# A change to a kernel

A Trainium2 kernel in raw Bass. Each change is traced through the code before it is run; then its result is given, and at the end why.

## The inputs

From the reference program:

~~~python
D_MODEL = 1024
BATCH = 1
SEQ = 512
DEPTH = 1
CHUNK = 64
Q_BLOCK = 128
ROPE_THETA = 10000.0
EPS = 1e-6
GN_EPS = 1e-5
NEG_BIG = -1e30
A_HEADS = 8
A_HEAD_DIM = 64
IDX_HEADS = 8
IDX_DIM = 64
TOPK_MAX = 256
A_WIDTH = A_HEADS * A_HEAD_DIM
R_HEADS = 4
R_QK_DIM = 128
R_V_DIM = 256
R_WIDTH = R_HEADS * R_V_DIM
D_FF = 2816
PLE_DIM = 256
IN_SPLITS = (
    A_HEADS * A_HEAD_DIM,
    A_HEAD_DIM,
    A_HEAD_DIM,
    IDX_HEADS * IDX_DIM,
    IDX_DIM,
    IDX_HEADS,
    R_HEADS * R_QK_DIM,
    R_HEADS * R_QK_DIM,
    R_HEADS * R_V_DIM,
    R_HEADS * R_V_DIM,
    D_MODEL,
    D_MODEL,
)
IN_WIDTH = sum(IN_SPLITS)
N_MIXERS = 4
NORM_EPS = 1e-6
GLA_HEADS = 4
GLA_DK = D_MODEL // 2
GLA_DV = D_MODEL
GLA_RANK = 16
GLA_TAU = 16.0
GLA_CHUNK = 64
GLA_IN = 2 * GLA_DK + 2 * GLA_DV + GLA_RANK
RWKV_HEAD = 64
RWKV_HEADS = D_MODEL // RWKV_HEAD
RWKV_DECAY_RANK = 64
RWKV_A_RANK = 64
RWKV_GATE_RANK = 128
RWKV_GN_EPS = 64e-5
RWKV_SHIFT_MIXES = 6
SB_HEADS = 16
def setup_inputs(seed=0):
    out = dict(first_inputs(seed))
    for name, value in second_inputs(seed + 1).items():
        if name != "x":
            out[name + "_2"] = value
    return out
def setup_inputs(seed=0):
    import zlib
    import numpy as np
    out = dict(_drawn_inputs(seed))
    spreads = {}
    factors = {'ffn1_norm': 3.48,
     'ret_gn': 4.979,
     'ffn2_norm': 3.613,
     'ple_norm': 31.231,
     'l0_gla_out_norm_2': 5.097,
     'l0_norm2_2': 4.155,
     'l0_ffn_conv_b_2': 4.284,
     'final_norm_2': 8.376}
    for name, (base, spread) in spreads.items():
        noise = np.random.default_rng([zlib.crc32(name.encode()), seed]).standard_normal(out[name].shape)
        drawn = base * np.exp(spread * noise) if base else spread * noise
        out[name] = jnp.asarray(drawn.astype(out[name].dtype))
    for name, factor in factors.items():
        out[name] = (out[name] * factor).astype(out[name].dtype)
    return out
~~~

## The kernel

This version passes the check below. Parts that the changes do not touch are left out, as marked.

~~~python
from contextlib import ExitStack
import numpy as np
import concourse.bass as bass
from concourse import mybir
F32 = mybir.dt.float32
F32R = mybir.dt.float32r
I32 = mybir.dt.int32
ALU = mybir.AluOpType
ACT = mybir.ActivationFunctionType
AX_X = mybir.AxisListType.X
P = 128
S = 512
NT = S // P
D = 1024
KD = D // P
FF = 2816
KF = FF // P
CHUNK = 64
TOPK = min(256, S // 4)
TOPK_STEPS = 8
A_HEADS, A_DIM = 8, 64
AVW = A_DIM + A_HEADS
R_HEADS, R_QK, R_V = 4, 128, 256
G_HEADS, G_DK, G_DV, G_RANK, G_TAU = 4, 128, 256, 16, 16.0
# ... lines 25 to 29 left out
RING = 4
BANKS = 4
SLAB = 8 * P
# ... lines 33 to 43 left out
NCOLS = sum(n for _, n in VECTORS)
C_ID, C_MASK, C_INV_A, C_INV_R, C_SGN_A, C_SGN_R, NCONST = 0, P, P + CHUNK, P + CHUNK + 1, P + CHUNK + 2, P + CHUNK + 3, P + CHUNK + 4
# ... lines 46 to 110 left out
        self.first = {}
    def up(self, name):
        self.first[name] = (self.slabs, self.tiles)
# ... lines 114 to 119 left out
        self.first[name] = (self.slabs, self.tiles)
# ... lines 121 to 130 left out
        self.first[name] = (self.slabs, self.tiles)
# ... lines 132 to 139 left out
def layer_program(nc, A, out):
# ... lines 141 to 151 left out
    with ExitStack() as ctx:
        def sb(name, shape, dt=F32, on=ctx):
            return on.enter_context(nc.sbuf_tensor(name, shape, dt))
        def sem(name):
            return ctx.enter_context(nc.semaphore(name))
        w_raw = sb("w_raw", [P, RING, SLAB])
        w_hi = sb("w_hi", [P, RING, SLAB], F32R)
        w_lo = sb("w_lo", [P, RING, SLAB], F32R)
        h = sb("h", [P, KD, S])
        u_hi = sb("u_hi", [P, KD, S], F32R)
        u_lo = sb("u_lo", [P, KD, S], F32R)
        tmp = sb("tmp", [P, 6, S])
        side = sb("side", [P, 2, S])
        ssum = sb("ssum", [P, S])
        rstd = sb("rstd", [P, S])
        ones = sb("ones", [P, P])
        cols = sb("cols", [P, NCOLS])
        consts = sb("consts", [P, NCONST])
# ... lines 170 to 172 left out
        gate_t, up_t, sq = tmp[:, 0:2, :], tmp[:, 2:4, :], tmp[:, 4:6, :]
# ... lines 174 to 211 left out
        with ExitStack() as region:
# ... lines 213 to 215 left out
            with ExitStack() as inner:
                proj = sb("proj", [P, KD, S], F32, inner)
                p_raw = sb("p_raw", [P, 2, S], F32, inner)
                p_hi = sb("p_hi", [P, 2, S], F32R, inner)
                p_lo = sb("p_lo", [P, 2, S], F32R, inner)
# ... lines 221 to 231 left out
        acc = ctx.enter_context(nc.psum_tensor("acc", [P, BANKS, S], F32))
        aux = ctx.enter_context(nc.psum_tensor("aux", [P, 4, S], F32))
        tok_ms, tok_out = aux[:, 0, 16:24], aux[:, 0, 32:40]
        raw_loaded = [sem(f"raw_loaded{i}") for i in range(RING)]
        x_loaded = [sem(f"x_loaded{i}") for i in range(KD)]
        vec_loaded = sem("vec_loaded")
        consts_loaded = sem("consts_loaded")
# ... lines 239 to 243 left out
        hi_ready = sem("hi_ready")
        lo_ready = sem("lo_ready")
        slab_used = sem("slab_used")
        tile_done = sem("tile_done")
        tile_freed = sem("tile_freed")
        u_hi_ready = sem("u_hi_ready")
        u_ready = sem("u_ready")
        sq_ready = sem("sq_ready")
        sq_added = sem("sq_added")
# ... lines 253 to 255 left out
        rstd_spread = sem("rstd_spread")
# ... lines 257 to 263 left out
        hid_ready = sem("hid_ready")
# ... lines 265 to 300 left out
        plain_copied = sem("plain_copied")
# ... lines 302 to 308 left out
        gke_ready = sem("gke_ready")
        gs_done = sem("gs_done")
        gsc_ready = sem("gsc_ready")
        gkv_done = sem("gkv_done")
        gst_ready = sem("gst_ready")
        go_sq = sem("go_sq")
        gon_ready = sem("gon_ready")
# ... lines 316 to 322 stand in the diff
        for s in MIX:
            if s[0] == "rlo":
                split_steps += [(s, 0), (s, 1)]
            elif s[0] in ("attend", "mg"):
                split_steps += [(s, 0)]
        split_steps += [(("gt", c), 0) for c in range(KD)]
        made_steps = [s for s in split_steps if s[0][0] != "attend"]
# ... lines 330 to 334 left out
        for s in attend_steps:
            pt_base[s] = sum(2 * (t[1] + 1) for t in attend_steps[:attend_steps.index(s)])
        FFNS = 3
        def nth(steps, step):
            return steps.index(step)
# ... lines 340 to 358 left out
        def blk(b):
            return slice(b * P, (b + 1) * P)
# ... lines 361 to 364 left out
        def _(sp):
            def load(n, src):
                if n >= RING:
                    sp.wait_ge(lo_ready, n - RING + 1)
                sp.dma_start(w_raw[:, n % RING, 0:plan.width[n]], src).then_inc(raw_loaded[n % RING], 16)
            def load_up(name, w, first=0):
                n0 = plan.first[name][0]
                with sp.Fori(first // RING, 2 * KF // RING) as i:
                    for j in range(RING):
                        sp.wait_ge(lo_ready, i * RING + (n0 + j - RING + 1))
                        sp.dma_start(w_raw[:, (n0 + j) % RING, :], w[i * RING + j]).then_inc(raw_loaded[(n0 + j) % RING], 16)
            def load_down(name, w):
                n0 = plan.first[name][0]
                with sp.Fori(0, 2) as i:
                    for j in range(4 * DOWN_SLABS):
                        width, at = plan.width[n0 + j], (j % DOWN_SLABS) * SLAB
# ... lines 381 to 395 stand in the diff
            mix_end = plan.first["up2"][0]
            loaded = [mix0]
            def load_mix(upto):
                while loaded[0] < min(upto, mix_end):
                    n = loaded[0]
                    load(n, A["w_avw"] if n == avw else A["w_mix"][n - mix0 - (n > avw)])
                    loaded[0] += 1
            load_mix(mix0 + 3)
            sp.wait_ge(tile_done, plan.first["mix"][1])
            sp.dma_start(dec[:, :], A["decay"][0]).then_inc(dec_loaded, 16)
            for step in MIX:
                n, t = plan.first[step]
                load_mix(n + 6)
                if step[0] in ROPE:
                    z = nth(rope_steps, step)
                    half = 64 if step[0] in ("rq", "rk") else 32
                    sp.wait_ge(tile_freed, t + 1)
                    for g in range(P // half):
                        to, of = g * half, (g ^ 1) * half
                        sp.dma_start(up_t[to:to + half, z % 2, :], gate_t[of:of + half, z % 2, :]).then_inc(swapped[z % 2], 16)
                if step == ("rot", "kk"):
                    sp.wait_ge(rope_ready, 1)
                    for rows in (slice(0, 64), slice(64, 128)):
                        sp.dma_start(ikd[rows, :], wts[0:64, 0:S]).then_inc(keys_copied, 16)
                        sp.dma_start(akd[rows, :], wts[64:128, 0:S]).then_inc(keys_copied, 16)
                if step[0] == "ry" and step[1] + 1 < R_HEADS:
                    sp.wait_ge(rw_ready, NT * (step[1] + 1))
                    sp.dma_start(dec[:, :], A["decay"][step[1] + 1]).then_inc(dec_loaded, 16)
# ... lines 424 to 428 left out
            sp.wait_ge(tile_done, plan.first["ple"][1])
            sp.dma_start(p_raw[:, :, :], A["pT"]).then_inc(ple_loaded, 16)
# ... lines 431 to 440 left out
            for c in range(KD):
                sp.wait_ge(out_ready, c + 1)
                sp.dma_start(out[c], h[:, c, :]).then_inc(out_stored, 16)
            sp.wait_ge(out_stored, 16 * KD)
        @block.gpsimd
        def _(pool):
# ... lines 447 to 449 left out
            def lo_part(slot, width, count):
                pool.wait_ge(hi_ready, count)
                pool.tensor_tensor(w_lo[:, slot, 0:width], w_raw[:, slot, 0:width], w_hi[:, slot, 0:width].bitcast(F32),
                                   ALU.subtract).then_inc(lo_ready, 1)
            def lo_run(n0, n1):
                rounds = (n1 - n0) // RING
                if rounds:
                    with pool.Fori(0, rounds) as i:
                        for j in range(RING):
                            lo_part((n0 + j) % RING, SLAB, i * RING + (n0 + j + 1))
                for n in range(n0 + rounds * RING, n1):
                    lo_part(n % RING, SLAB, n + 1)
            def lo_down(n0):
                with pool.Fori(0, 2) as i:
                    for j in range(4 * DOWN_SLABS):
                        lo_part((n0 + j) % RING, plan.width[n0 + j], i * (4 * DOWN_SLABS) + (n0 + j + 1))
            def rotate(of):
# ... lines 467 to 473 left out
                    pool.wait_ge(rs_done, NT * of[1])
                if kind == "aq":
                    pool.wait_ge(idx_scored, A_HEADS * len(index_units))
                pool.tensor_tensor(dst, x, cos, ALU.mult)
                pool.wait_ge(swapped[z % 2], 16 * sum(2 if s[0] in ("rq", "rk") else 4 for s in rope_steps[z % 2:z + 1:2]))
                pool.tensor_tensor(y, y, sin, ALU.mult).then_inc(rotated, 1)
                pool.wait_ge(rotated, z + 1)
                pool.tensor_tensor(dst, dst, y, ALU.add).then_inc(rope_ready, 1)
            def at(name):
                return plan.first[name][0]
            lo_run(0, at("down1"))
            lo_down(at("down1"))
            n = at("mix")
            for step in MIX:
                slabs = PROJECTS.get(step[0], (0, 0))[0]
                while n < plan.first[step][0] + slabs + RING and n < at("up2"):
                    lo_part(n % RING, plan.width[n], n + 1)
                    n += 1
                if step[0] == "rv":
                    for i in range(2):
                        pool.wait_ge(mean_ready, 2 * step[1] + i + 1)
                        part, mean = rv[:, step[1] % 2, 2 * i:2 * i + 2, :], v_mean[:, 4 * (step[1] % 2) + 2 * i:4 * (step[1] % 2) + 2 * i + 2]
                        pool.tensor_tensor(part, part, mean.unsqueeze(2).to_broadcast([P, 2, R_V]), ALU.add).then_inc(rv_ready, 1)
                if step[0] == "rlo":
                    for half in range(2):
                        pool.wait_ge(split_hi, nth(split_steps, (step, half)) + 1)
                        c = 2 * step[1] + half
                        pool.tensor_tensor(yr_lo[:, c, :], y_sq[:, half, :], yr_hi[:, c, :].bitcast(F32), ALU.subtract).then_inc(yr_ready, 1)
# ... lines 502 to 510 left out
        def _(act):
            done = [0]
            def hi_part(slot, width, count, used):
# ... lines 514 to 516 left out
                act.activation(w_hi[:, slot, 0:width], w_raw[:, slot, 0:width], ACT.Copy).then_inc(hi_ready, 1)
            def split_slabs(upto):
                while done[0] < min(upto, N):
                    n = done[0]
                    used = None
                    if n >= RING:
                        kind, count = plan.release[n - RING]
                        used = (tile_done if kind == "tile" else slab_used, count)
                    hi_part(n % RING, plan.width[n], load_count(n), used)
                    done[0] += 1
            def norm_chunk(k, c, gain, tile=None):
                if tile is not None:
                    act.wait_ge(tile_freed, tile + 1)
                if gain is not None:
                    act.activation(u_hi[:, c, :], h[:, c, :], ACT.Copy, scale=gain).then_inc(u_hi_ready, 1)
                e = SQ[k] + c
                if e >= 2:
                    act.wait_ge(sq_added, e - 1)
                act.activation(sq[:, e % 2, :], h[:, c, :], ACT.Square).then_inc(sq_ready, 1)
            def root_tok(stat):
                act.wait_ge(stat_done, stat)
                act.activation(tok_root[:, 0:NT], aux[:, 0, 0:NT], ACT.Sqrt, bias=eps[:, 0:1], scale=1.0 / D).then_inc(root_ready, 1)
            def root(k):
                act.wait_ge(stat_done, k + 1)
                act.activation(sq[:, 1, :], aux[:, 0, :], ACT.Sqrt, bias=eps[:, 0:1], scale=1.0 / D).then_inc(root_ready, 1)
            def ffn_up(f, name):
                n0, t0 = plan.first[name]
# ... lines 544 to 561 left out
            def conv_up(f, name):
                n0, t0 = plan.first[name]
                def conv_col(vector, i2, p, part):
                    return cols[:, bass.ds(i2 + (COL[vector] + part * KF + p), 1)]
                def last_tap(part, dst, i2, p):
                    act.wait_ge(tile_freed, i2 * 2 + (t0 + 2 * p + part + 1))
                    act.activation(dst, (z_gate, z_up)[part][:, 2:2 + S], ACT.Identity, scale=conv_col("conv_w2", i2, p, part),
                                   bias=conv_col("conv_b", i2, p, part)).then_inc(conv_tap, 1)
                def hidden_hi(i2, p):
                    act.wait_ge(prod_ready, i2 + (f * KF + p + 1))
                    act.activation(hid_hi[:, i2 + p, :], conv_v, ACT.Copy).then_inc(prod_hi, 1)
# ... lines 573 to 583 left out
                pair(0, 0, lambda: split_slabs(n0 + RING + 1), lambda: split_slabs(n0 + RING + 2), True)
                rounds = KF // 2 - 1
                with act.Fori(0, rounds) as i:
                    for p in (1, 2):
                        def ahead(j):
                            n = n0 + RING + j
                            hi_part(n % RING, SLAB, i * 16 + load_count(n), (tile_done, i * 4 + (t0 + j + 1)))
                        pair(i * 2, p, lambda: ahead(2 * p), lambda: ahead(2 * p + 1))
                done[0] = n0 + RING + 2 * (2 * rounds + 1)
                pair(0, KF - 1, lambda: split_slabs(n0 + RING + 2 * KF - 1), lambda: split_slabs(n0 + RING + 2 * KF))
                hidden_hi(0, KF - 1)
            def ffn_down(name, k, gain):
                n0, t0 = plan.first[name]
                for m in range(KD):
                    if m < KD - 1:
                        split_slabs(n0 + DOWN_SLABS * (m + 1) + RING)
                    norm_chunk(k, m, gain(m), t0 + m)
                    if name == "down2" and m == KD - 1:
                        split_slabs(plan.first["ple"][0] + 2)
                        act.wait_ge(ple_loaded, 16)
                        for c in range(2):
                            act.activation(p_hi[:, c, :], p_raw[:, c, :], ACT.Copy).then_inc(p_split, 1)
                            act.activation(aux[:, 2 + c, :], p_raw[:, c, :], ACT.Copy).then_inc(plain_copied, 1)
                    if m == KD - 1:
                        split_slabs(n0 + DOWN_SLABS * (m + 1) + RING)
                    if name == "down1" and 1 <= m <= len(TABLES):
                        table(m - 1)
            def table(i):
                dst, scale = TABLES[i][2:]
                act.wait_ge(angle_ready, i + 1)
                act.activation(dst, gate_t[:, 1, :], ACT.Sin, scale=1.0 if scale is None else consts[:, scale:scale + 1]).then_inc(table_ready, 1)
            def split_to_hi(step, half, dst, src):
                act.wait_ge(split_in, nth(made_steps, (step, half)) + 1)
# ... lines 617 to 634 stand in the diff
            ffn_down("down1", 1, lambda m: col("mix_norm", m))
            root_tok(2)
            for step in MIX:
                kind = step[0]
                n, t = plan.first[step]
                if kind in GATES:
                    split_slabs(n + PROJECTS[kind][0] + RING)
# ... lines 642 to 649 left out
                elif kind == "index":
                    nk = (step[1] + 1) * P
                    for hd in range(2 * step[2], 2 * step[2] + 2):
# ... lines 653 to 656 left out
                        act.activation(sq[:, j % 2, 0:nk], aux[:, 2 + j % 2, 0:nk], ACT.Relu, scale=A_DIM ** -0.5).then_inc(idx_relu, 1)
# ... lines 658 to 675 left out
                elif kind == "attend":
                    b = step[1]
                    for g in range(2 * (b + 1)):
                        gg = pt_base[step] + g
                        act.wait_ge(pt_done, gg + 1)
                        act.activation(pt[:, gg % 2, :], aux[:, gg % 2, :], ACT.Copy).then_inc(pt_ready, 1)
                    act.wait_ge(tile_freed, t + 1)
                    act.activation(ya_hi[:, :, blk(b)], tmp[:, 0, :].rearrange("p (c q) -> p c q", c=4), ACT.Copy).then_inc(split_hi, 1)
# ... lines 684 to 728 left out
            for step in GLA:
# ... lines 730 to 752 left out
                elif kind == "gsc":
# ... lines 754 to 757 left out
                    act.activation(gket[:, :, :], aux[:, 3, :].rearrange("p (a b) -> p a b", a=NT), ACT.Copy).then_inc(gke_ready, 1)
                elif kind == "gout":
                    r = step[1]
                    for tt in range(NT):
# ... lines 762 to 764 left out
                        act.activation(sq[:, tt % 2, 0:G_DV], go[:, r, tt, :], ACT.Square,
# ... lines 766 to 776 left out
                split_slabs(n + PROJECTS.get(kind, (0, 0))[0] + RING)
            root(9)
            conv_up(2, "up3")
            ffn_down("down3", 6, lambda m: None)
            root(10)
        @block.vector
        def _(dve):
            step_no = [0]
            def link(ins):
                step_no[0] += 1
                ins.then_inc(dve_step, 1)
                dve.wait_ge(dve_step, step_no[0])
            def col(name, c):
                return cols[:, COL[name] + c:COL[name] + c + 1]
            def norm_chunk(k, c, gain):
                if gain is not None:
# ... lines 793 to 809 stand in the diff
            def newton(dst, x, root):
                link(dve.reciprocal(root, root))
                link(dve.tensor_tensor(x, x, root, ALU.mult))
                link(dve.tensor_tensor(x, x, root, ALU.mult))
                link(dve.tensor_scalar(x, x, -0.5, 1.5, ALU.mult, ALU.add))
                return dve.tensor_tensor(dst, x, root, ALU.mult)
            def rstd_of_norm(roots, count):
                dve.wait_ge(root_ready, roots)
                inverse_root(rstd[:, :], aux[:, 0, :], 1.0 / D, NORM_EPS, sq[:, 0, :], sq[:, 1, :]).then_inc(rstd_ready, 1)
                dve.wait_ge(rstd_ready, count)
            def spread_diag(i, tok):
                return dve.tensor_tensor(sq[:, i, :].rearrange("p (a b) -> p a b", a=NT), ident.unsqueeze(1).to_broadcast([P, NT, P]),
                                         tok.unsqueeze(2).to_broadcast([P, NT, P]), ALU.mult)
            def rstd_by_token(roots, count, k):
                dve.wait_ge(root_ready, roots)
                link(inverse_root(tok_out[:, 0:NT], aux[:, 0, 0:NT], 1.0 / D, NORM_EPS, tok_ms[:, 0:NT], tok_root[:, 0:NT]))
                spread_diag(0, tok_out[:, 0:NT]).then_inc(diag_ready, 1)
                dve.tensor_copy(rstd_tok[:, :], tok_out[:, 0:NT])
                dve.wait_ge(rstd_spread, SPREAD.index(k) + 1)
                dve.tensor_copy(rstd[:, :], aux[:, 1, :]).then_inc(rstd_ready, 1)
                dve.wait_ge(rstd_ready, count)
            def ffn_up(f, name):
                t0 = plan.first[name][1]
                with dve.Fori(0, KF // 2) as i:
                    for b in range(2):
                        dve.wait_ge(tile_done, i * 4 + (t0 + 2 * b + 1))
                        dve.tensor_tensor(gate_t[:, b, :], acc[:, (t0 + 2 * b) % BANKS, :], rstd[:, :], ALU.mult).then_inc(tile_freed, 1)
                        dve.wait_ge(tile_done, i * 4 + (t0 + 2 * b + 2))
                        dve.tensor_tensor(up_t[:, b, :], acc[:, (t0 + 2 * b + 1) % BANKS, :], rstd[:, :], ALU.mult).then_inc(tile_freed, 1)
                        dve.wait_ge(gate_act, i * 2 + (GATES_FFN[f] + b + 1))
                        dve.wait_ge(tile_freed, i * 4 + (t0 + 2 * b + 2))
                        dve.tensor_tensor(up_t[:, b, :], gate_t[:, b, :], up_t[:, b, :], ALU.mult).then_inc(prod_ready, 1)
                        dve.wait_ge(prod_hi, i * 2 + (f * KF + b + 1))
                        dve.tensor_tensor(hid_lo[:, i * 2 + b, :], up_t[:, b, :], hid_hi[:, i * 2 + b, :].bitcast(F32),
                                          ALU.subtract).then_inc(hid_ready, 1)
            def conv_up(f, name):
                t0 = plan.first[name][1]
# ... lines 847 to 850 left out
                def evict(part, i2, p):
                    c = 2 * p + part
                    dve.wait_ge(tile_done, i2 * 2 + (t0 + c + 1))
                    if p:
                        dve.wait_ge(conv_done, i2 * 2 + (c - 1))
                    dve.tensor_tensor((z_gate, z_up)[part][:, 2:2 + S], acc[:, (t0 + c) % BANKS, :], rstd[:, :], ALU.mult).then_inc(tile_freed, 1)
                def taps(part, y, i2, p):
                    z, c = (z_gate, z_up)[part], 2 * p + part
                    dve.wait_ge(conv_tap, i2 * 2 + (c + 1))
                    dve.scalar_tensor_tensor(y, z[:, 1:1 + S], conv_col("conv_w1", i2, p, part), y, ALU.mult, ALU.add).then_inc(conv_step, 1)
# ... lines 861 to 868 left out
                def hidden_lo(i2, p):
                    dve.wait_ge(prod_hi, i2 + (f * KF + p + 1))
                    dve.tensor_tensor(hid_lo[:, i2 + p, :], conv_v, hid_hi[:, i2 + p, :].bitcast(F32), ALU.subtract).then_inc(hid_ready, 1)
# ... lines 872 to 888 left out
            def table(i):
                inv, quarter = TABLES[i][:2]
                angle, turns = gate_t[:, 1, :], rstd[:, :]
                if i == 0:
                    dve.wait_ge(pos_loaded, 16)
                    dve.wait_ge(consts_loaded, 16)
                else:
                    dve.wait_ge(table_ready, i)
                link(dve.tensor_scalar(angle, gate_t[:, 0, :].bitcast(I32), consts[:, inv:inv + 1], None, ALU.mult))
                link(dve.tensor_scalar(turns.bitcast(I32), angle, 1.0 / TWO_PI, quarter, ALU.mult, ALU.add))
                link(dve.tensor_copy(turns, turns.bitcast(I32)))
                for part in (PI_A, PI_B, PI_C):
                    link(dve.scalar_tensor_tensor(angle, turns, -part, angle, ALU.mult, ALU.add))
                link(dve.tensor_scalar(angle, angle, quarter * TWO_PI, PI_MAX, ALU.add, ALU.min))
                dve.tensor_scalar(angle, angle, -PI_MAX, None, ALU.max).then_inc(angle_ready, 1)
            def ffn_down(name, k, gain, half):
                t0 = plan.first[name][1]
                for m in range(KD):
                    dve.wait_ge(tile_done, t0 + m + 1)
                    dve.scalar_tensor_tensor(h[:, m, :], acc[:, (t0 + m) % BANKS, :], half, h[:, m, :],
                                             ALU.mult, ALU.add).then_inc(tile_freed, 1)
                    norm_chunk(k, m, gain(m))
                    if name == "down1" and m < len(TABLES):
                        table(m)
            def lo_part(step, half, dst, src, hi):
                dve.wait_ge(split_hi, nth(split_steps, (step, half)) + 1)
                dve.tensor_tensor(dst, src, hi.bitcast(F32), ALU.subtract).then_inc(split_ready, 1)
            dve.wait_ge(vec_loaded, 16)
            for c in range(KD):
# ... lines 918 to 924 stand in the diff
            dve.wait_ge(table_ready, 4)
            dve.tensor_copy(cos_r[:, :], up_t[:, 0, :])
            link(dve.tensor_copy(sin_r[:, :], up_t[:, 1, :]))
            for step in MIX:
                kind = step[0]
                n, t = plan.first[step]
                bank = acc[:, t % BANKS, :]
                if kind in PROJECTS:
                    dve.wait_ge(tile_done, t + 1)
# ... lines 934 to 940 left out
                elif kind == "rv":
                    v = rv[:, step[1] % 2, :, :]
                    for i in range(2):
                        dve.wait_ge(tile_done, t + i + 1)
                        part = v[:, 2 * i:2 * i + 2, :]
                        dve.tensor_tensor(part, acc[:, (t + i) % BANKS, :].rearrange("p (a b) -> p a b", a=2),
# ... lines 947 to 961 left out
                elif kind == "index":
# ... lines 963 to 965 left out
                    for hd in range(2 * step[2], 2 * step[2] + 2):
# ... lines 967 to 969 left out
                        if hd == 0:
                            dve.tensor_scalar(score, sq[:, j % 2, 0:nk], w, None, ALU.mult).then_inc(idx_added, 1)
                        else:
                            dve.wait_ge(idx_added, j)
                            dve.scalar_tensor_tensor(score, sq[:, j % 2, 0:nk], w, score, ALU.mult, ALU.add).then_inc(idx_added, 1)
# ... lines 975 to 1040 left out
                elif kind == "wa":
                    if step[1]:
                        dve.wait_ge(split_ready, nth(lo_steps, (("mg", step[1] - 1), 0)) + 1)
                    for i in range(2):
                        dve.wait_ge(tile_done, t + i + 1)
                        dve.tensor_copy(gate_t[:, i, :], acc[:, (t + i) % BANKS, :]).then_inc(tile_freed, 1)
# ... lines 1047 to 1049 left out
                elif kind == "mg":
# ... lines 1051 to 1055 left out
                    dve.tensor_tensor(x, x, branch_b[m % 4], ALU.add).then_inc(split_in, 1)
                    lo_part(step, 0, mg_lo[:, m, :], x, mg_hi[:, m, :])
                elif kind == "wout":
                    m = step[1]
                    dve.tensor_tensor(h[:, m, :], bank, h[:, m, :], ALU.add).then_inc(tile_freed, 1)
                    norm_chunk(2, m, col("ffn2_norm", m))
            rstd_of_norm(7, 3)
            ffn_up(1, "up2")
            ffn_down("down2", 3, lambda m: col("ple_norm", m), 0.5)
            link(dve.tensor_tensor(small[:, 48:48 + KD], cols[:, COL["final_norm"]:COL["final_norm"] + KD],
                                   cols[:, COL["l0_norm1"]:COL["l0_norm1"] + KD], ALU.mult))
            link(dve.tensor_tensor(gain_sq, cols[:, COL["final_norm"]:COL["final_norm"] + KD],
                                   cols[:, COL["final_norm"]:COL["final_norm"] + KD], ALU.mult))
            for c in range(2):
                dve.wait_ge(p_split, c + 1)
                dve.wait_ge(plain_copied, c + 1)
                dve.tensor_tensor(p_lo[:, c, :], aux[:, 2 + c, :], p_hi[:, c, :].bitcast(F32), ALU.subtract).then_inc(hid_ready, 1)
            rstd_by_token(8, 4, 3)
            def ple_add(m):
                dve.wait_ge(gate_act, gates_before(("pgate", m)) + 1)
                gate = aux[:, 2 + m % 2, :]
                link(dve.tensor_tensor(gate, gate, proj[:, m, :], ALU.mult))
                dve.tensor_tensor(h[:, m, :], h[:, m, :], gate, ALU.add).then_inc(h_updated, 1)
            def gla_lo(c):
                dve.wait_ge(u_hi_ready, KD * 4 + c + 1)
                dve.scalar_tensor_tensor(u_lo[:, c, :], h[:, c, :], small[:, 48 + c:49 + c], u_hi[:, c, :].bitcast(F32),
                                         ALU.mult, ALU.subtract).then_inc(u_ready, 1)
            def ple_squares(m):
                dve.wait_ge(sq_ready, SQ[4] + m + 1)
                if m == 0:
                    dve.tensor_copy(aux[:, 0, :], sq[:, 0, :])
                    dve.tensor_scalar(aux[:, 1, :], sq[:, 0, :], gain_sq[:, 0:1], None, ALU.mult).then_inc(sq_added, 1)
                else:
                    dve.wait_ge(sq_added, SQ[4] + m)
                    total, total2 = (ssum[:, :], ssum2) if m == KD - 1 else (aux[:, 0, :], aux[:, 1, :])
                    dve.tensor_tensor(total, aux[:, 0, :], sq[:, m % 2, :], ALU.add)
                    dve.scalar_tensor_tensor(total2, sq[:, m % 2, :], gain_sq[:, m:m + 1], aux[:, 1, :], ALU.mult, ALU.add).then_inc(sq_added, 1)
            for step in PLE_STEPS:
                n, t = plan.first[step]
                if step[0] == "pgate":
# ... lines 1096 to 1099 left out
                    dve.wait_ge(tile_done, t + 1)
                    dve.tensor_tensor(gate_t[:, m % 2, :], acc[:, t % BANKS, :], rstd[:, :], ALU.mult).then_inc(tile_freed, 1)
# ... lines 1102 to 1107 left out
                else:
                    for i in range(4):
                        dve.wait_ge(tile_done, t + i + 1)
                        dve.tensor_copy(proj[:, 4 * step[1] + i, :], acc[:, (t + i) % BANKS, :]).then_inc(tile_freed, 1)
# ... lines 1112 to 1123 left out
            link(dve.tensor_scalar(a_tok, aux[:, 0, 0:NT], 1.0 / D, NORM_EPS, ALU.mult, ALU.add))
            link(dve.tensor_scalar(small[:, 12:12 + NT], a_tok, NORM_EPS, None, ALU.mult))
            dve.scalar_tensor_tensor(x_tok, aux[:, 0, NT:2 * NT], 1.0 / D, small[:, 12:12 + NT], ALU.mult, ALU.add).then_inc(ms2_ready, 1)
            dve.wait_ge(root_ready, 10)
            link(newton(tok_out, tok_ms, tok_root))
            spread_diag(0, tok_out[:, 0:NT])
            spread_diag(1, tok_out[:, NT:2 * NT]).then_inc(diag_ready, 1)
            dve.tensor_copy(rstd_tok[:, :], tok_out[:, 0:NT])
            keep = ssum
            link(dve.memset(keep[:, :], 1.0))
            link(dve.memset(keep[:, 0:S:CHUNK], 0.0))
            dve.wait_ge(rstd_spread, 3)
            link(dve.tensor_copy(rstd[:, :], aux[:, 1, :]))
            dve.tensor_copy(gres, aux[:, 2, :]).then_inc(rstd_ready, 1)
            dve.wait_ge(rstd_ready, 5)
            for step in GLA:
                kind = step[0]
                n, t = plan.first[step]
                bank = acc[:, t % BANKS, :]
                if kind in PROJECTS:
                    dve.wait_ge(tile_done, t + 1)
                if kind == "alow":
                    dve.tensor_tensor(alow_t[0:G_RANK, :], bank[0:G_RANK, :], rstd[0:G_RANK, :], ALU.mult).then_inc(tile_freed, 1)
                elif kind == "alpha":
                    for c in range(G_HEADS):
                        dve.wait_ge(tile_done, t + c + 1)
                        dve.tensor_scalar(gcum[:, c, :], acc[:, (t + c) % BANKS, :], col("b_alpha", c), None, ALU.add).then_inc(tile_freed, 1)
                    dve.memset(gsc[:, :, :], 0.0)
                elif kind == "cum":
                    for c in range(G_HEADS):
                        dve.wait_ge(al_ln, 2 * G_HEADS + c + 1)
                        link(dve.scalar_tensor_tensor(tmp[:, c, :], gcum[:, c, :], 0.0, tmp[:, c, :], ALU.min, ALU.subtract))
                        dve.tensor_tensor_scan(gcum[:, c, :], keep[:, :], tmp[:, c, :], 0.0, ALU.mult, ALU.add).then_inc(al_ready, 1)
# ... lines 1157 to 1161 left out
                elif kind == "gv":
                    for i in range(2):
                        dve.wait_ge(tile_done, t + i + 1)
                        dve.tensor_tensor(gvt[:, step[1] % 2, 2 * i:2 * i + 2, :], acc[:, (t + i) % BANKS, :].rearrange("p (a b) -> p a b", a=2),
                                          rstd_tok[:, 2 * i:2 * i + 2].unsqueeze(2).to_broadcast([P, 2, G_DV]), ALU.mult).then_inc(tile_freed, 1)
                elif kind == "gpre":
# ... lines 1168 to 1170 left out
                    dve.tensor_tensor(up_t[:, 0, :].rearrange("p (n c) -> p n c", c=CHUNK), cum[:, :, CHUNK - 1:CHUNK].to_broadcast([P, S // CHUNK, CHUNK]),
                                      cum, ALU.subtract).then_inc(gd_ready, 1)
# ... lines 1173 to 1233 left out
        def _(pe):
# ... lines 1235 to 1238 left out
            def slabs_ready(n):
                pe.wait_ge(lo_ready, n + 1)
# ... lines 1241 to 1249 left out
            def sums(k):
                pe.wait_ge(sq_added, SQ[k + 1])
                claim(0)
                if k in SPREAD:
                    for i, total in enumerate((ssum, ssum2) if k == 4 else (ssum,)):
                        for tt in range(NT):
                            last = pe.matmul(aux[:, 0, i * NT + tt:i * NT + tt + 1], total[:, blk(tt)], ones[:, 0:1], start=True, stop=True)
                else:
                    last = pe.matmul(aux[:, 0, :], ones[:, :], ssum[:, :], start=True, stop=True)
                last.then_inc(stat_done, 1)
                for bank in range(3):
                    free_when[bank] = (rstd_ready, k + 1)
            def spread(k):
                pe.wait_ge(diag_ready, SPREAD.index(k) + 1)
                for i in range(2 if k == 4 else 1):
                    last = pe.matmul(aux[:, 1 + i, :], ones[:, :], sq[:, i, :], start=True, stop=True)
                last.then_inc(rstd_spread, 1)
            def fm_tile(t, blocks, x_hi, x_lo, ready=None, between=None, used=None):
                o = free_bank(t)
                seen = None
                for k, (n, b) in enumerate(blocks):
                    if n != seen:
                        slabs_ready(n)
                        seen = n
                    if ready is not None:
                        pe.wait_ge(*ready(k))
                    if between is not None and k == 6:
                        between()
                    last = mm3(o, (n % RING, blk(b)), x_hi[:, k, :], x_lo[:, k, :], k == 0, k == len(blocks) - 1)
                    if used is not None and k < KD - 1:
                        last.then_inc(used, 1)
                last.then_inc(tile_done, 1)
            def token_tiles(t, n, width, per_tile, per_slab, between=None):
                for i in range(NT // per_tile):
                    free_bank(t + i)
                    for tt in range(i * per_tile, (i + 1) * per_tile):
                        if between is not None and tt in between:
                            between[tt]()
                        o = acc[:, (t + i) % BANKS, (tt % per_tile) * width:(tt % per_tile + 1) * width]
                        for k in range(KD):
                            slot = (n + k // per_slab) % RING
                            columns = slice((k % per_slab) * width, (k % per_slab + 1) * width)
                            slabs_ready(n + k // per_slab)
                            pe.matmul(o, u_lo[:, k, blk(tt)], w_hi[:, slot, columns], start=k == 0, stop=False)
# ... lines 1294 to 1304 stand in the diff
                        pe.wait_ge(lo_ready, i * RING + (n0 + j + 1))
                        pe.wait_ge(tile_freed, i * RING + (t0 + j - BANKS + 1))
                        for b in range(KD):
                            last = mm3(acc[:, (t0 + j) % BANKS, :], ((n0 + j) % RING, blk(b)), u_hi[:, b, :], u_lo[:, b, :], b == 0, b == KD - 1)
                        last.then_inc(tile_done, 1)
            def ffn_down(f, name):
                n0, t0 = plan.first[name]
                with pe.Fori(0, 2) as i:
                    for m in range(4):
                        o = acc[:, (t0 + m) % BANKS, :]
                        pe.wait_ge(tile_freed, i * 4 + (t0 + m - BANKS + 1))
                        for k in range(KF):
                            j = DOWN_SLABS * m + k // 8
                            if k % 8 == 0:
                                pe.wait_ge(lo_ready, i * (4 * DOWN_SLABS) + (n0 + j + 1))
                            if k == 0 or k >= KF - 4:
                                pe.wait_ge(hid_ready, HIDDEN[f] - KF + max(k + 1, KF - 4))
                            last = mm3(o, ((n0 + j) % RING, blk(k % 8)), hid_hi[:, k, :], hid_lo[:, k, :], k == 0, k == KF - 1)
                            if k % 8 == 7:
                                last.then_inc(slab_used, 1)
                        last.then_inc(tile_done, 1)
# ... lines 1326 to 1329 left out
            for step in MIX:
# ... lines 1331 to 1335 left out
                elif kind == "avw":
                    o = free_bank(t)
                    slabs_ready(n)
                    for k in range(KD):
                        if k == 6:
                            spread(1)
                        last = mm3(o[0:AVW, :], (n % RING, slice(k * AVW, (k + 1) * AVW)), u_hi[:, k, :], u_lo[:, k, :], k == 0, k == KD - 1)
                    last.then_inc(tile_done, 1)
                elif kind == "avt":
                    pe.wait_ge(tile_freed, plan.first[("avw",)][1] + 1)
                    pe.wait_ge(consts_loaded, 16)
                    claim(3)
                    for tt in range(NT):
                        last = pe.transpose(aux[:, 3, tt * AVW:(tt + 1) * AVW], y_sq[0:AVW, 0, blk(tt)], ident[0:AVW, 0:AVW])
                    last.then_inc(avt_done, 1)
# ... lines 1351 to 1374 left out
                elif kind == "ry":
# ... lines 1376 to 1379 left out
                    for jt in range(NT):
                        pe.wait_ge(rw_ready, NT * r + jt + 1)
                        nq = S - jt * P
                        for half in range(2):
                            last = pe.matmul(aux[:, half, jt * P:S], rv[:, r % 2, jt, blk(half)], wts[:, wts_at[jt]:wts_at[jt] + nq],
# ... lines 1385 to 1404 left out
                elif kind == "attend":
# ... lines 1406 to 1408 left out
                    def turn(g):
# ... lines 1410 to 1413 left out
                        for i in range(4):
                            last = pe.transpose(aux[:, (base + g) % 2, blk(i)], probs_of(b, 2 * i + parity)[:, blk(kt)], ident)
# ... lines 1416 to 1419 left out
                    for g, (parity, kt) in enumerate(groups):
# ... lines 1421 to 1423 left out
                        last = pe.matmul(o[64 * parity:64 * parity + 64, :], avt[:, kt, 0:A_DIM], pt[:, (base + g) % 2, :],
# ... lines 1425 to 1449 left out
            for step in GLA:
                kind = step[0]
                n, t = plan.first[step]
                if kind == "alow":
                    o = free_bank(t)
                    slabs_ready(n)
                    for k in range(KD):
                        pe.wait_ge(u_ready, KD * 4 + k + 1)
                        last = mm3(o[0:G_RANK, :], (n % RING, slice(k * G_RANK, (k + 1) * G_RANK)), u_hi[:, k, :], u_lo[:, k, :], k == 0, k == KD - 1)
# ... lines 1459 to 1469 left out
                elif kind == "gsc":
# ... lines 1471 to 1473 left out
                    for tt in range(NT):
                        last = pe.transpose(aux[:, 3, blk(tt)], up_t[:, 1, blk(tt)], ident)
# ... lines 1476 to 1478 left out
                    for tt in range(NT):
                        for e in range(2):
                            tok = slice(tt * P + e * CHUNK, tt * P + (e + 1) * CHUNK)
                            last = pe.matmul(aux[e * CHUNK:(e + 1) * CHUNK, 2, tt * CHUNK:(tt + 1) * CHUNK], gki[:, tok], gqd[:, tok], start=True, stop=True)
# ... lines 1483 to 1495 left out
                elif kind == "gout":
                    r = step[1]
                    pe.wait_ge(gsc_ready, r + 1)
                    for tt in range(NT):
# ... lines 1500 to 1502 left out
                        last = pe.matmul(o, gsc[:, tt, :], gvt[:, r % 2, tt, :], start=True, stop=True)
                        for e in range(2):
                            c = 2 * tt + e
                            if c:
                                pe.wait_ge(gst_ready, 7 * r + c)
                                last = pe.matmul(o[e * CHUNK:(e + 1) * CHUNK, :], gqd[:, c * CHUNK:(c + 1) * CHUNK], gst[:, c - 1, :],
# ... lines 1509 to 1511 left out
                elif kind == "gt":
# ... lines 1513 to 1515 left out
                    for tt in range(NT):
                        last = pe.transpose(aux[:, 2 + c % 2, blk(tt)], go[:, c // 2, tt, blk(c % 2)], ident)
# ... lines 1518 to 1535 left out
def _shape_constants():
    consts = np.zeros((P, NCONST), np.float32)
# ... lines 1538 to 1550 left out
def kernel(**inputs):
# ... lines 1552 to 1554 left out
    consts, decay = _shape_constants()
# ... lines 1556 to 1593 left out
    vectors = {"ffn1_norm": a["ffn1_norm"], "mix_norm": a["mix_norm"], "ret_gn": a["ret_gn"], "ffn2_norm": a["ffn2_norm"],
# ... lines 1595 to 1619 left out
    feeds, A = {}, {}
    for name, v in arrays.items():
        v = np.ascontiguousarray(v)
        feeds[f"in_{name}"] = v
        A[name] = nc.dram_tensor(f"in_{name}", v.shape, mybir.dt.from_np(v.dtype), kind="ExternalInput").ap()
# ... lines 1625 to 1628 left out
~~~

## The check

Each version is built for the chip and then run in the instruction-level simulator with its race detector on. The run must end, and the outputs must be finite and agree with the reference within bounds. A version can fail by a data race, a semaphore race, a deadlock, NaN or inf, wrong values, a read of memory that it has not written, or a refusal by the build. The simulator fills memory that was never written with NaN and refuses most reads of bytes that still belong to an earlier tile. The race detector takes semaphore waits and drains, with what follows from them, as order. Queue order serves between TensorE's matmuls and transposes, except in the row-tile case below; on another engine it does not order a compute instruction's write after an earlier compute instruction's read, whatever the distance. It also counts as data races, when nothing orders them, two engines on one PSUM bank and 32-partition quadrant, reads included; two matmuls from different row tiles of one tiling mode into one bank and quadrant; and two Pool instructions in which different Q7 cores both read or both write the same 16 partitions, the cores being counted from each operand's start partition. A wait on an engine's compute instruction covers its earlier compute instructions. Most reads of SBUF or PSUM bytes last written under another tensor's name are refused, padding included.

## Change 1, to the kernel above

~~~diff
--- before.py
+++ after.py
@@ -316,7 +316,7 @@
         gt_done = sem("gt_done")
         branch_b = [gated_b[:, :], side[:, 0, :], side[:, 1, :], ssum[:, :]]
         SQ = [0, 8, 16, 24, 32, 40, 48, 56]
-        SPREAD = [1, 3, 4]
+        SPREAD = [0, 1, 3, 4]
         rope_steps = [s for s in MIX if s[0] in ROPE]
         gate_steps = [s[1:] if s[0] == "gate" else s for s in MIX + PLE_STEPS + GLA if s[0] in ("rg", "gate", "pgate", "gr")]
         split_steps = []
@@ -381,15 +381,13 @@
                         sp.wait_ge(lo_ready, i * (4 * DOWN_SLABS) + (n0 + j - RING + 1))
                         sp.dma_start(w_raw[:, (n0 + j) % RING, 0:width],
                                      w[i * 4 + j // DOWN_SLABS][:, at:at + width]).then_inc(raw_loaded[(n0 + j) % RING], 16)
+            sp.dma_start(cols[:, :], A["vectors"]).then_inc(vec_loaded, 16)
             load(0, A["w_up1"][0])
-            sp.dma_start(cols[:, :], A["vectors"]).then_inc(vec_loaded, 16)
-            for c in range(KD):
-                sp.dma_start(h[:, c, :], A["xT"][c]).then_inc(x_loaded[c], 16)
-                if c == 3:
-                    load(1, A["w_up1"][1])
+            load(1, A["w_up1"][1])
+            sp.dma_start(consts[:, :], A["consts"]).then_inc(consts_loaded, 16)
+            sp.wait_ge(x_loaded[4], 16)
             for n in range(2, RING):
                 load(n, A["w_up1"][n])
-            sp.dma_start(consts[:, :], A["consts"]).then_inc(consts_loaded, 16)
             load_up("up1", A["w_up1"], RING)
             load_down("down1", A["w_down1"])
             mix0, avw = plan.first["mix"][0], plan.first[("avw",)][0]
@@ -617,18 +615,21 @@
                 act.activation(dst, src, ACT.Copy).then_inc(split_hi, 1)
             def col(name, c):
                 return cols[:, COL[name] + c:COL[name] + c + 1]
+            for c in range(KD):
+                act.dma_start(h[:, c, :], A["xT"][c]).then_inc(x_loaded[c], 16)
             split_slabs(1)
             act.wait_ge(vec_loaded, 16)
             for c in range(KD):
                 act.wait_ge(x_loaded[c], 16)
                 act.activation(u_hi[:, c, :], h[:, c, :], ACT.Copy, scale=col("ffn1_norm", c)).then_inc(u_hi_ready, 1)
-            split_slabs(2)
+                if c == 1:
+                    split_slabs(2)
             for c in range(KD):
                 norm_chunk(0, c, None)
-                if c in (3, 7):
+                if c in (1, 4):
                     split_slabs(3 + c // 4)
             act.wait_ge(consts_set, 3)
-            root(0)
+            root_tok(1)
             ffn_up(0, "up1")
             act.wait_ge(hid_ready, KF)
             act.dma_start(gate_t[:, 0, :].bitcast(I32), A["positions"]).then_inc(pos_loaded, 16)
@@ -793,17 +794,17 @@
                     u_lo_chunk(k, c, gain)
                 e = SQ[k] + c
                 dve.wait_ge(sq_ready, e + 1)
-                add_squares(ssum, e, c == 0)
+                add_squares(e, c == 0, e + 1 == SQ[k + 1] - (k == 6))
             def u_lo_chunk(k, c, gain):
                 dve.wait_ge(u_hi_ready, KD * k + c + 1)
                 dve.scalar_tensor_tensor(u_lo[:, c, :], h[:, c, :], gain, u_hi[:, c, :].bitcast(F32),
                                          ALU.mult, ALU.subtract).then_inc(u_ready, 1)
-            def add_squares(total, e, first):
+            def add_squares(e, first, last):
                 if first:
-                    dve.tensor_copy(total[:, :], sq[:, e % 2, :]).then_inc(sq_added, 1)
+                    dve.tensor_copy(aux[:, 3, :], sq[:, e % 2, :]).then_inc(sq_added, 1)
                 else:
                     dve.wait_ge(sq_added, e)
-                    dve.tensor_tensor(total[:, :], total[:, :], sq[:, e % 2, :], ALU.add).then_inc(sq_added, 1)
+                    dve.tensor_tensor(ssum[:, :] if last else aux[:, 3, :], aux[:, 3, :], sq[:, e % 2, :], ALU.add).then_inc(sq_added, 1)
             def inverse_root(dst, ms, scale, epsilon, x, root):
                 link(dve.tensor_scalar(x, ms, scale, epsilon, ALU.mult, ALU.add))
                 return newton(dst, x, root)
@@ -918,7 +919,8 @@
                 u_lo_chunk(0, c, col("ffn1_norm", c))
             for c in range(KD):
                 norm_chunk(0, c, None)
-            rstd_of_norm(1, 1)
+            dve.wait_ge(consts_loaded, 16)
+            rstd_by_token(1, 1, 0)
             ffn_up(0, "up1")
             ffn_down("down1", 1, lambda m: col("mix_norm", m), 0.5)
             rstd_by_token(2, 2, 1)
@@ -1294,11 +1296,42 @@
                             pe.matmul(o, u_hi[:, k, blk(tt)], w_lo[:, slot, columns], start=False, stop=False)
                             last = pe.matmul(o, u_hi[:, k, blk(tt)], w_hi[:, slot, columns], start=False, stop=k == KD - 1)
                     last.then_inc(tile_done, 1)
+            def first_tiles():
+                def high(t, c):
+                    pe.matmul(acc[:, t, :], w_hi[:, t, blk(c)], u_hi[:, c, :], start=c == 0, stop=False)
+                def low_x(t, c):
+                    pe.matmul(acc[:, t, :], w_hi[:, t, blk(c)], u_lo[:, c, :], start=False, stop=False)
+                def low_w(t, c):
+                    return pe.matmul(acc[:, t, :], w_lo[:, t, blk(c)], u_hi[:, c, :], start=False, stop=c == KD - 1)
+                pe.wait_ge(hi_ready, 1)
+                for c in range(KD):
+                    pe.wait_ge(u_hi_ready, c + 1)
+                    high(0, c)
+                    pe.wait_ge(u_ready, c + 1)
+                    low_x(0, c)
+                    if c == 4:
+                        pe.wait_ge(hi_ready, 2)
+                    if c >= 4:
+                        high(1, 2 * (c - 4))
+                        high(1, 2 * (c - 4) + 1)
+                slabs_ready(0)
+                for c in range(KD):
+                    last = low_w(0, c)
+                last.then_inc(tile_done, 1)
+                for c in range(KD):
+                    low_x(1, c)
+                slabs_ready(1)
+                for c in range(KD):
+                    last = low_w(1, c)
+                last.then_inc(tile_done, 1)
             def ffn_up(k, name):
                 n0, t0 = plan.first[name]
-                for j in range(RING):
-                    fm_tile(t0 + j, [(n0 + j, b) for b in range(KD)], u_hi, u_lo, (lambda c: (u_ready, KD * k + c + 1)) if j == 0 else None)
-                    if j == (1 if k == 0 else 0):
+                if k == 0:
+                    first_tiles()
+                for j in range(2 if k == 0 else 0, RING):
+                    fm_tile(t0 + j, [(n0 + j, b) for b in range(KD)], u_hi, u_lo, (lambda c: (u_ready, KD * k + c + 1)) if j == 0 else None,
+                            (lambda: spread(0)) if k == 0 and j == 3 else None)
+                    if j == (2 if k == 0 else 0):
                         sums(k)
                 with pe.Fori(1, 2 * KF // RING) as i:
                     for j in range(RING):
~~~

### Trace

1. Hunks in order.
 - `SPREAD` becomes `[0, 1, 3, 4]`, which shifts every `SPREAD.index(k)` and touches `diag_ready` and `rstd_spread`.
 - SP: `vectors` goes first, then slabs 0 and 1, then consts, then a wait on `x_loaded[4]`, then slabs 2 and 3.
 - ACT: it now issues the eight `h` loads, `split_slabs` moves, and `root(0)` becomes `root_tok(1)`.
 - DVE `norm_chunk`/`add_squares`: the running sum moves from `ssum` to `aux[:, 3, :]`, and the last add writes `ssum`. The last add has a `(k == 6)` term.
 - DVE start: a `consts_loaded` wait, then `rstd_by_token(1, 1, 0)`.
 - PE: `first_tiles()` covers tiles 0 and 1, `sums(0)` follows tile 2, and `spread(0)` runs inside tile 3.

2. Startup loads. ACT issues `act.dma_start(h[:, c, :], ...)` for c = 0..7 before any wait, so SP's `sp.wait_ge(x_loaded[4], 16)` is met by a DMA that depends on nothing. Each `x_loaded[c]` has one DMA of 16. ACT waits `x_loaded[c]` before reading `h`, and DVE reads `h` after `u_hi_ready`. `vec_loaded` precedes `cols` on both engines. No cycle appears here.

3. ACT splits. Slab 0 is split first, slab 1 after u_hi chunk 1, slab 2 after square 1 (`3 + 1 // 4` = 3), and slab 3 after square 4 (`3 + 4 // 4` = 4). Square e >= 2 waits `sq_added` e-1. DVE supplies that after its eight `u_lo` chunks, which need only `u_hi_ready`. All are reachable.

4. `first_tiles`. Tile 0: `high(0, 0)` has start, then 8 highs, 8 low_x and 8 low_w, with stop at c = 7. Tile 1 at c = 4 issues highs 0 and 1, at c = 5 highs 2 and 3, and at c = 7 highs 6 and 7. The index never exceeds c, and `u_hi_ready >= c + 1` has passed. Its start is on chunk 0. `low_x(1, c)` comes after `u_ready` 8. The open groups lie in banks 0 and 1 of `acc`, so neither start clears the other's written bits: the Trainium skill's PSUM page makes the cleared region one bank by the written quadrants. `slabs_ready(0)` and `slabs_ready(1)` precede the low_w matmuls. `tile_done` reaches 2. This part is correct.

5. Can `spread(0)` deadlock in tile 3? `sums(0)` needs `sq_added` 8, which needs only ACT squares and DVE adds. `root_tok(1)` needs `stat_done` 1 and increments `root_ready` to 1. DVE then increments `diag_ready` to 1. PE waits `SPREAD.index(0) + 1` = 1. DVE waits `rstd_spread` 1 before any `ffn_up` eviction, and tiles 0..3 use four fresh banks. It closes without a cycle.

6. `spread_diag(0)` overwrites `sq[:, 0, :]`, last read by DVE's add e = 6. Is that read ordered? Add 7 executes `dve.wait_ge(sq_added, 7)`, which covers it. The identity comes from `consts`, and `dve.wait_ge(consts_loaded, 16)` was added before it. It closes.

7. Operand legality of the new add: one PSUM input `aux[:, 3, :]` and one SBUF input `sq`, fp32 output to PSUM or SBUF. DVE may do this. The first chunk of each norm writes the bank before the first read. It closes.

8. Who else uses `aux` bank 3 while a norm is running? In ACT's `ffn_down`, for `down2` at m = 7, after `norm_chunk(3, 7)`:
 `act.wait_ge(ple_loaded, 16)` and then `act.activation(aux[:, 2 + c, :], p_raw[:, c, :], ACT.Copy)`; c = 1 writes bank 3.
 On DVE the matching step is e = 31, where `e + 1 == SQ[4]` = 32, so the add is the last one. It executes `dve.tensor_tensor(ssum[:, :], aux[:, 3, :], sq[:, 1, :], ALU.add)` after `sq_ready` 32.

9. Is that DVE read ordered before the ACT write? ACT's `norm_chunk(3, 7)` waits `tile_freed` for tile m = 7. That covers add e = 30, since it precedes the `h` update on DVE. It also waits `sq_added >= 30`. Neither covers add 31, which starts only after ACT's own square 31. The split for `plan.first["ple"][0] + 2` concerns slab counts from PE. `ple_loaded` comes from an SP DMA issued after `sp.wait_ge(tile_done, plan.first["ple"][1])`, and `tile_done` is raised by PE. PE's `sums(3)` waits `sq_added` 32, but it follows the last `down2` tile, so it is not behind that `tile_done`. No printed edge leads from DVE's add 31 to ACT's write of bank 3.

10. The two accesses touch the same bytes, in the same bank and all quadrants, from two engines. The order is absent on every schedule. The PSUM page also counts ACT and DVE on one bank and quadrant as a collision. The earlier code read `ssum` there and never met bank 3, so the fault is new. If ACT wins, `ssum` would also take plain PLE data.

11. The `SPREAD` shift, counted. `rstd_spread` rises at k = 0, 1, 3, 4 to 1, 2, 3, 4. `rstd_by_token(2, 2, 1)` waits 2 and `rstd_by_token(8, 4, 3)` waits 3, both through the index. The k = 4 code is written out and unchanged: `dve.wait_ge(rstd_spread, 3)`, followed by `link(dve.tensor_copy(rstd[:, :], aux[:, 1, :]))`. The value 3 was already reached by the spread of k = 3. PE's `spread(4)` writes `aux[:, 1, :]` and `aux[:, 2, :]` after `diag_ready` 4, with nothing making DVE wait for it. This is a second race, later in the program, and it would read stale rows.

12. The `(k == 6)` term. For k = 6 the chunks are e = 48..55, and `SQ[7] - 1` = 55 makes e = 54 the last. If `norm_chunk` runs all eight chunks for `down3`, then e = 55 adds into `aux[:, 3, :]` while `ssum` lacks chunk 7. The DVE call for `down3` is left out, so a special last chunk cannot be excluded. At worst this is wrong values at the very end.

13. The remaining bank 3 users around k = 2 and k = 5 sit partly in left-out lines. For k = 1, `sums(1)` waits `sq_added` 16, so PE's `claim(3)` in `avt` follows the last DVE read. No earlier fault shows in the printed code.

14. Weighing. The first fault met is the unordered pair of steps 8 to 10: DVE's final square add of norm 3 reads `aux` bank 3 while ACT copies PLE data into it. The missed `rstd_spread` count of step 11 follows, and both are data races. The doubtful k = 6 term comes only after them. Startup and `first_tiles` hold together, so a build refusal or a hang is unlikely. The forecast is a data race.

Verdict before the run: it fails with a data race (chance of passing: 3 in 100).

### Result

The version failed with a data race.

~~~text
PsumBankConflict: PSUM bank conflict (core 0): Activation WRITE(aux) and the earlier DVE READ(aux) both use PSUM bank 7, partitions 0-31, and nothing orders them: the earlier instruction is DVE instruction #730 and engine Activation is only synchronized with DVE instructions through #728.
Prior Instruction I-4252 : DVE TensorTensor wait:S[sq_added]>=31 out=[dt.float32@ssum_set:[[512, 128], [1, 512]]] in=[dt.float32@aux_set+1536:[[2048, 128], [1, 512]], dt.float32@tmp_set+2560:[[3072, 128], [1, 512]]] op=AluOpType.add  update:S[sq_added]++1
Current Instruction I-2366 : ACT Activation out=[dt.float32@aux_set+1536:[[2048, 128], [1, 512]]] in=[dt.float32@p_raw_set+512:[[1024, 128], [1, 512]], 0, 1, 0] func=ActivationFunctionType.Copy  update:S[plain_copied]++1
Prior Instruction Traceback:
  File 
~~~

## Trying a fix

Steps 8 to 10: I-4252 (DVE #730, `sq_added` >= 31) is add 31 reading `aux` bank 3 (PSUM bank 7); I-2366 is ACT's c = 1 copy, synchronized only through #728. ACT needs `sq_added` 32. Step 11's stale `rstd_spread` 3 must become 4. The traceback is cut.

~~~diff
--- before.py
+++ after.py
@@ -600,4 +600,5 @@
                         split_slabs(plan.first["ple"][0] + 2)
                         act.wait_ge(ple_loaded, 16)
+                        act.wait_ge(sq_added, SQ[4])
                         for c in range(2):
                             act.activation(p_hi[:, c, :], p_raw[:, c, :], ACT.Copy).then_inc(p_split, 1)
@@ -1135,5 +1136,5 @@
             link(dve.memset(keep[:, :], 1.0))
             link(dve.memset(keep[:, 0:S:CHUNK], 0.0))
-            dve.wait_ge(rstd_spread, 3)
+            dve.wait_ge(rstd_spread, SPREAD.index(4) + 1)
             link(dve.tensor_copy(rstd[:, :], aux[:, 1, :]))
             dve.tensor_copy(gres, aux[:, 2, :]).then_inc(rstd_ready, 1)
~~~

`SQ[4]` is 32, raised by add 31 itself, so ACT's copy follows the bank read. That add needs only ACT's square 31, already issued, so no cycle forms. The fourth `rstd_spread` comes from `spread(4)` after the fourth `diag_ready`, which DVE raises beforehand. The remaining risk is another bank 3 user or the k = 6 chunk in left-out lines, hidden by the first stop; passing is likely. Chance of passing: 85 in 100.

The patched version gave wrong values.

~~~text
output 0 (1, 512, 1024): relative error 6.945e-02 (under 2e-2 is asked for); farthest at (0, 284, 72): 35.50503921508789 for 32.425621032714844
~~~

### A second try, on top of the first

The first fault is gone: the detector no longer stops, and wrong values that it hid now show. The new message gives 35.505 for 32.426 at the farthest place, a ratio of 1.095, and a relative error of 6.945e-02. A root taken over seven chunks of eight enlarges a row by about sqrt(8/7) = 1.069. Step 12's term does that. In `norm_chunk`, `- (k == 6)` makes 54 + 1 equal `SQ[7]` - 1 = 55, so add 54 writes `ssum` with chunks 0 to 6. The printed `ffn_down` calls `norm_chunk` for all eight m, so add 55 puts chunk 7 into `aux[:, 3, :]`. `sums(6)` waits for `sq_added` 56 but multiplies `ssum`. The `down3` call is left out and likely uses that `ffn_down`. The repair must make add 55 the last.

~~~diff
--- before.py
+++ after.py
@@ -796,5 +796,5 @@
                 e = SQ[k] + c
                 dve.wait_ge(sq_ready, e + 1)
-                add_squares(e, c == 0, e + 1 == SQ[k + 1] - (k == 6))
+                add_squares(e, c == 0, e + 1 == SQ[k + 1])
             def u_lo_chunk(k, c, gain):
                 dve.wait_ge(u_hi_ready, KD * k + c + 1)
~~~

Add 54 now stays in `aux` bank 3, and add 55 reads it and writes the full `ssum` for `sums(6)`. Every norm through `norm_chunk` then ends alike, and no count changes. The size of the error fits one missing chunk in the final norm. The risk is a left-out `down3` path that treats chunk 7 specially and relied on the term, or a smaller error hidden under this one; passing is likely. Chance of passing: 93 in 100.

The patched version passed the check.

The pass confirms the k = 6 reading and the two earlier hunks together; no run tested the `rstd_spread` hunk alone, and the patched version was not run on a chip. The patch cures the fault. ACT's wait also holds the c = 0 copies, which bank 3 does not need. "Needs only ACT's square 31" is false: add 31 also waits for `sq_added` 31, which DVE's own add 30 raises, so there is still no cycle. `spread(4)`'s call was guessed.

## Why change 1 failed

The deciding rule is on the Trainium skill's PSUM page: two engines on one bank and quadrant need an order. The page measures an error and wrong or dropped data when such accesses overlap. Nothing in the failing version prevents that on a chip, though no run shows whether the two overlap there. Data is at risk too, since ACT overwrites the sum. Before the change the adds used `ssum`, so DVE's norm did not touch bank 3.

The second fault has a rule of its own: with the running sum in bank 3, the add that writes `ssum` has to be the last of its norm, because `sums(6)` takes the sum from `ssum` alone. A count of 56 shows that the adds are done, not that their results went there.

The trace in hindsight. Steps 8 to 10 decided the first run. Step 9's reach is borne out, though it rests partly on the left-out order of `sums(3)`.

Step 11's count was not reached in the first run. The patched version waits for 4, and no run isolated that hunk.

Step 12 left its doubt open because the DVE call for `down3` is left out. The second run gave wrong values, and dropping the `(k == 6)` term made the check pass, so the failing version did leave chunk 7 out of the final sum. Step 13 rests in part on left-out users of bank 3.

To carry over. When a running sum moves from SBUF into a PSUM bank, list every other engine's use of that bank, reads included, and check that each use in a shared quadrant is ordered against the sum's accesses, from the first write to the last read. Check also that the add which writes the result is the last one in every norm. When a list gains an entry, recount waits written as constants beside those that use its index.
